# A change to a kernel

A Trainium2 kernel in raw Bass. Each change is traced through the code before it is run; then its result is given, and at the end why.

## The inputs

From the reference program:

~~~python
D_MODEL = 2048
BATCH = 1
SEQ = 256
DEPTH = 2
N_META = 16
HEAD_DIM = 64
SSM_WIDTH = D_MODEL // 2
SSM_GROUP = 16
SSM_GROUPS = SSM_WIDTH // SSM_GROUP
SSM_STATE = 64
FOX_WIDTH = D_MODEL // 4
FOX_HEADS = FOX_WIDTH // HEAD_DIM
DSA_WIDTH = D_MODEL - SSM_WIDTH - FOX_WIDTH
DSA_HEADS = DSA_WIDTH // HEAD_DIM
KV_RANK = D_MODEL // 16
IDX_HEADS = 16
IDX_DIM = 64
TOPK_MAX = 256
ROPE_THETA = 500000.0
ROT_DIM = HEAD_DIM // 4
D_FF = 11 * D_MODEL // 4
CONV_WIDTH = 3
Q_BLOCK = 128
LN_EPS = 1e-5
RMS_EPS = 1e-6
NEG_INF = -1e30
DT_MIN = 0.001
DT_MAX = 0.1
ALPHA = (2.0 * DEPTH) ** 0.25
BETA = (8.0 * DEPTH) ** -0.25
IN_SPLITS = (SSM_WIDTH, FOX_WIDTH, FOX_WIDTH, FOX_WIDTH, FOX_HEADS, DSA_WIDTH, KV_RANK,
             IDX_HEADS * IDX_DIM, IDX_DIM, IDX_HEADS)
IN_WIDTH = sum(IN_SPLITS)
SPLIT_POINTS = tuple(int(s) for s in np.cumsum(IN_SPLITS)[:-1])
GROUP_SPLIT_POINTS = (SSM_WIDTH, SSM_WIDTH + FOX_WIDTH)
kernel_name = 'hybrid_s5_fox_dsa_trunk'
~~~

The reference program's inputs, by name, type and shape:

~~~text
x: float32 [1, 256, 2048]
meta_tokens: float32 [16, 2048]
ln_in_g: float32 [2048]
ln_in_b: float32 [2048]
w_in: float32 [2, 2048, 4312]
ssm_lam_re: float32 [2, 64, 64]
ssm_lam_im: float32 [2, 64, 64]
ssm_log_dt: float32 [2, 64]
ssm_b_re: float32 [2, 64, 64, 16]
ssm_b_im: float32 [2, 64, 64, 16]
ssm_c_re: float32 [2, 64, 16, 64]
ssm_c_im: float32 [2, 64, 16, 64]
ssm_d: float32 [2, 1024]
ssm_glu_w: float32 [2, 1024, 1024]
ssm_glu_b: float32 [2, 1024]
fox_f_bias: float32 [2, 8]
kv_norm_g: float32 [2, 128]
w_kv_up: float32 [2, 128, 1024]
mix_norm_g: float32 [2, 2048]
w_out: float32 [2, 2048, 2048]
ln1_g: float32 [2, 2048]
ln1_b: float32 [2, 2048]
w_up: float32 [2, 2048, 11264]
conv_w: float32 [2, 3, 11264]
conv_b: float32 [2, 11264]
w_down: float32 [2, 5632, 2048]
ln2_g: float32 [2, 2048]
ln2_b: float32 [2, 2048]
~~~

## The kernel

This version passes the check below. Parts that the changes do not touch are left out, as marked.

~~~python
from contextlib import ExitStack
import concourse.bass as bass
import numpy as np
from concourse import mybir
F32 = mybir.dt.float32
F32R = mybir.dt.float32r
ALU = mybir.AluOpType
ACT = mybir.ActivationFunctionType
AX_X = mybir.AxisListType.X
P = 128
D_MODEL, SEQ, N_META, DEPTH = 2048, 256, 16, 2
NT = SEQ + N_META
HEAD = 64
SSM_W, GROUP, STATE = D_MODEL // 2, 16, 64
HEADS = 8
KV_RANK = 128
IDX_HEADS = 16
TOPK = min(256, SEQ // 4)
D_FF = 11 * D_MODEL // 4
ALPHA = (2.0 * DEPTH) ** 0.25
LN_EPS, RMS_EPS = 1e-5, 1e-6
# ... lines 22 to 24 left out
SCALE = HEAD ** -0.5
TWO_PI_LOW = 6.283185
ROUND = 12582912.0
DT = D_MODEL // P
FT = D_FF // P
UT = SSM_W // P
ST = SSM_W // GROUP * STATE // P
MASK_T = 96
QT = [(s, min(MASK_T, NT - s)) for s in range(0, NT, MASK_T)]
NQ = len(QT)
KB = 4
SLOTS = 4
# ... lines 37 to 54 left out
U0, CKV, FFIW, IQ0, DQ0, FK0, FV0, FQ0, IK, PADT = 0, 8, 9, 10, 18, 22, 26, 30, 34, 35
CH = 4
NJ = NT // CH
PW = CH + 1
# ... lines 59 to 64 left out
GATE_STEP = 8
IN_BLOCKS = PHASES["in"][0] * PHASES["in"][1]
CHUNKS = DT // 2
# ... lines 68 to 82 stand in the diff
PARAM = {}
_at = 0
for _name, _cols in (("ln_in_g", DT), ("ln_in_b", DT), ("ln1_g", DEPTH * DT), ("ln1_b", DEPTH * DT),
                     ("ln2_g", DEPTH * DT), ("ln2_b", DEPTH * DT), ("mix_g", DEPTH * DT),
# ... lines 87 to 91 left out
PARAM_COLS = _at
def hybrid_trunk(nc, x, stream, consts, params, ssm_b, ssm_c, w_kv, out):
    with ExitStack() as ctx:
        def sem(name):
            return ctx.enter_context(nc.semaphore(name))
        base = (nc.sbuf_base + 63) // 64 * 64
        cursor = {"at": base}
        def place(name, shape, dt=F32, at=None):
            size = 4 * int(np.prod(shape[1:]))
            where = cursor["at"] if at is None else at
            t = nc.alloc_sbuf_tensor_at(name, shape, dt, offset=where)
            if at is None:
                cursor["at"] += (size + 31) // 32 * 32
            return t, where + (size + 31) // 32 * 32
        h, _ = place("h", [P, DT, NT])
        x_lo, _ = place("x_lo", [P, DT, NT], F32R, at=base)
        raw, _ = place("raw", [P, SLOTS, KB, 2 * P])
        w_hi, _ = place("w_hi", [P, SLOTS, KB, 2 * P], F32R)
        par, _ = place("par", [P, PARAM_COLS])
        ones, _ = place("ones_p", [P, P])
        rstd, _ = place("rstd", [P, NT])
# ... lines 113 to 123 left out
        hsum, _ = place("hsum", [P, 2, NT], at=ffn_end)
        assert e <= nc.sbuf_usable_end, (e, nc.sbuf_usable_end)
        end = nc.sbuf_usable_end
        sq_first, _ = place("sq_first", [P, DT, NT], at=high)
        sq_down, e = place("sq_down", [P, DT, NT], at=w_lo_end)
        assert e <= end, (e, end)
        proj, e = place("proj", [P, 36, NT], at=high)
        kv, e = place("kv", [P, 8, NT], at=e)
        y_lo = [place("gated_lo", [P, UT, NT], F32R, at=e)[0], place("attended_lo", [P, UT, NT], F32R, at=high)[0]]
        in_lo = [place("in_lo_a", [P, SLOTS // 2, KB, 2 * P], F32R, at=e)[0]]
        yssm, e = place("yssm", [P, UT, NT], at=e)
        wkv, e = place("wkv", [P, 1024], at=e)
        cst, e = place("cst", [P, CONST_COLS], at=e)
# ... lines 137 to 156 stand in the diff
        y_hi, e = place("y_hi", [P, DT, NT], F32R, at=y_at)
        b_st, e = place("b_st", [P, UT, 2, 4, GROUP], at=mixer_end)
        c_st, e = place("c_st", [P, UT, 2, 4, GROUP], at=e)
# ... lines 160 to 176 left out
        fgate, e = place("fgate", [8, 2, NT], at=e)
        cum, e = place("cum", [P, NT], F32R, at=max(e, y_at + UT * NT * 4))
        assert y_at + UT * NT * 4 <= e - NT * 4 and e <= end, (e, end)
        ps = ctx.enter_context(nc.psum_tensor("ps", [P, 8, 512], F32))
        def const(name, rows=P, cols=None):
            at, n = CONST[name]
            return cst[0:rows, at:at + (cols or n)]
# ... lines 184 to 197 left out
        def param(name, at, n=1, rows=P):
            o = PARAM[name][0] + at
            return par[0:rows, o:o + n]
        w_loaded = [sem(f"w_loaded{s}") for s in range(SLOTS)]
        block_used = sem("block_used")
        hi_made, in_lo_made, lo_made = sem("hi_made"), sem("in_lo_made"), sem("lo_made")
        psum_free = sem("psum_free")
        x_loaded = [sem(f"x_loaded{c}") for c in range(4)]
        par_loaded, mix_loaded, ones_made = sem("par_loaded"), sem("mix_loaded"), sem("ones_made")
        mean_made, centered, squared, var_made, dev_made = (sem(n) for n in (
            "mean_made", "centered", "squared", "var_made", "dev_made"))
        pivot_made, spread_made = sem("pivot_made"), sem("spread_made")
        h_summed, sq_summed, scaled = sem("h_summed"), sem("sq_summed"), sem("scaled")
        h_made, xhi_made, xlo_made = sem("h_made"), sem("xhi_made"), sem("xlo_made")
        dt_made, freq_made, trig_made, c_made = (sem(n) for n in ("dt_made", "freq_made", "trig_made", "c_made"))
        turns_made, table_made, abs_made, zeroed = (sem(n) for n in ("turns_made", "table_made", "abs_made", "zeroed"))
        abp_made, abt_mm, abt_made, cap_made, k_mm, kexp_made, skip_made = (sem(n) for n in (
            "abp_made", "abt_mm", "abt_made", "cap_made", "k_mm", "kexp_made", "skip_made"))
        p_made, p_read, s_made, y_mm, y_read = (sem(n) for n in ("p_made", "p_read", "s_made", "y_mm", "y_read"))
        gelu_made, sig_made, glu_made, glu_sq, glu_ms, glu_sd, ymul = (sem(n) for n in (
            "gelu_made", "sig_made", "glu_made", "glu_sq", "glu_ms", "glu_sd", "ymul"))
        glu_summed = sem("glu_summed")
        rot_made, roped = sem("rot_made"), sem("roped")
        ckv_sq, ckv_ms, ckv_sd, ckv_normed, kv_mm, kv_made = (sem(n) for n in (
            "ckv_sq", "ckv_ms", "ckv_sd", "ckv_normed", "kv_mm", "kv_made"))
        f_neg, f_exp, f_ln, cum_made = sem("f_neg"), sem("f_exp"), sem("f_ln"), sem("cum_made")
# ... lines 224 to 231 stand in the diff
        prod_made, ghi_made, g_made = sem("prod_made"), sem("ghi_made"), sem("g_made")
        dve_step = sem("dve_step")
        stored = sem("stored")
        block = ctx.enter_context(nc.Block())
        @block.sync
        def _(sp):
# ... lines 238 to 242 left out
            for l in range(DEPTH):
                mixer, gates, ffn = (first_block(l, p) + SLOTS for p in ("in", "glu", "out"))
                end_at = min(first_block(l + 1, "in") + SLOTS, DEPTH * BLOCKS_PER_LAYER)
                for first, last, free, count in ((mixer, gates, in_lo_made, first_low(l, "in")),
                                                 (gates, ffn, block_used, gates - SLOTS),
                                                 (ffn, end_at, lo_made, first_low(l, "out"))):
                    with sp.Fori(0, (last - first) // SLOTS) as it:
                        for b in range(SLOTS):
                            src = stream[bass.ds(it * SLOTS + (first + b), 1), :, :].rearrange("a p (k m) -> p (a k) m", k=KB)
                            sp.wait_ge(free, it * SLOTS + (count + b + 1))
                            sp.dma_start(raw[:, b, :, :], src).then_inc(w_loaded[b], 16)
# ... lines 254 to 258 left out
        def _(pool):
            nc.gpsimd.memset(ones[:, :], 1.0).then_inc(ones_made, 1)
# ... lines 261 to 271 left out
        def _(pe):
# ... lines 273 to 383 left out
            def side_products(l, step, half):
                ropes, kvs = ROPE_STEPS.get(step, ()), KV_STEPS.get(step, ())
                if half < len(ropes):
# ... lines 387 to 395 left out
                    pe.matmul(ps[:, rope_bank(r), 0:NT], const("perm"), rope_tile(r), start=True, stop=True).then_inc(rot_made, 1)
                if step == MS_STEP and half == 1:
# ... lines 398 to 400 left out
                    pe.matmul(ps[:, 7, 0:NT], ones[:, :], side[:, 1, :], start=True, stop=True).then_inc(ckv_ms, 1)
                if half < len(kvs):
# ... lines 403 to 409 left out
                    pe.matmul(ps[:, 7, 0:NT], wkv[:, t * P:(t + 1) * P], proj[:, PADT, :],
                              start=True, stop=True).then_inc(kv_mm, 1)
            def scores(l, n):
                kind, hd, q = n // (HEADS * NQ), n // NQ % HEADS, n % NQ
# ... lines 414 to 425 stand in the diff
                                   start=False, stop=True)
                else:
# ... lines 428 to 455 stand in the diff
                    if n == NQ:
                        pe.wait_ge(roped, ROPES * (l + 1))
                    for t in range(4):
                        src = proj[:, FV0 + t, ks:ks + kn] if n < NQ else kv[:, 4 + t, ks:ks + kn]
                        mm = pe.transpose(ps[0:kn, V_BANKS[n], t * P:t * P + P], src, const("ident"))
                    mm.then_inc(vt_made, 1)
            def index_scores(l, n):
                j, q = n // NQ, n % NQ
                qs, qn = QT[q]
                b = slice(64 * (j % 2), 64 * (j % 2) + 64)
                if n >= 4:
                    pe.wait_ge(idx_relu, l * 48 + n - 3)
                pe.matmul(ps[0:qn, 4 + n % 4, 0:qs + qn], proj[b, IQ0 + j // 2, qs:qs + qn],
                          proj[b, IK, 0:qs + qn], start=True, stop=True).then_inc(idx_mm, 1)
            def gate_group(l, g):
                pe.wait_ge(psum_free, first_group(l, "glu") + g + 1)
                for b in range(2):
                    n = 2 * g + b
                    pe.wait_ge(w_loaded[n % SLOTS], ((first_block(l, "glu") + n) // SLOTS + 1) * 16)
                    for kk in range(KB):
                        for j in range(2):
                            k = b * KB + kk
                            mm = pe.matmul(ps[:, 2 * (g % 2) + j, 0:NT], raw[:, n % SLOTS, kk, j * P:j * P + P],
                                           proj[:, U0 + k, :], start=k == 0, stop=k == 7)
                    mm.then_inc(block_used, 1)
            def output_transposes(l, kind, q):
# ... lines 482 to 489 stand in the diff
                mm.then_inc(yt_mm, 1)
            pe.wait_ge(ones_made, 1)
            first_norm_sums()
            for l in range(DEPTH):
# ... lines 494 to 496 left out
                for step in range(STEPS):
# ... lines 498 to 513 left out
                    else:
# ... lines 515 to 522 left out
                        if more:
                            in_blocks(l, step + 1, (2,))
                        side_products(l, step, 1)
# ... lines 526 to 564 stand in the diff
                pe.wait_ge(psum_free, first_group(l, "out") + 8 + 2)
                layer_norm_sums(ln)
                products(l, "up", x_parts, lambda k: (xlo_made, CHUNKS * ln + k // 2 + 1), LAST_T0[0] if l == DEPTH - 1 else 0)
# ... lines 568 to 572 left out
        def _(act):
            def cast(l, phase, n, loop=0):
# ... lines 575 to 579 left out
                act.activation(w_hi[:, slot, :, :], raw[:, slot, :, :], ACT.Copy).then_inc(hi_made, 1)
            def layer_norm(n, gain, shift):
                if n == 0:
# ... lines 583 to 586 left out
                    act.activation(rstd[:, :], ps[:, 6, 0:NT], ACT.Sqrt, bias=LN_EPS, scale=1.0 / D_MODEL).then_inc(dev_made, 1)
                else:
                    pivot_square(n, 4)
                    act.wait_ge(spread_made, n)
                    act.activation(rstd[:, :], rstd[:, :], ACT.Sqrt, bias=LN_EPS).then_inc(dev_made, 1)
                for c in range(CHUNKS):
                    act.wait_ge(scaled, CHUNKS * n + c + 1)
                    for k in range(2 * c, 2 * c + 2):
                        last = act.activation(h[:, k, :], h[:, k, :], ACT.Identity, bias=param(shift[0], shift[1] + k),
                                              scale=param(gain[0], gain[1] + k))
                    last.then_inc(h_made, 1)
                    if n < 2 * DEPTH:
                        act.wait_ge(h_made, CHUNKS * n + c + 1)
                        act.activation(x_hi[:, 2 * c:2 * c + 2, :], h[:, 2 * c:2 * c + 2, :], ACT.Copy).then_inc(xhi_made, 1)
# ... lines 601 to 608 left out
            for l in range(DEPTH):
# ... lines 610 to 659 left out
                for step in range(STEPS):
                    m = step // 2
                    if step == STEPS - 1:
                        act.wait_ge(y_read, UT * (l + 1))
                        act.activation(proj[:, 0:UT, :], proj[:, 0:UT, :], ACT.Gelu_apprx_tanh).then_inc(gelu_made, 1)
                    if step == MS_STEP + 1:
                        act.wait_ge(ckv_ms, l + 1)
                        act.activation(rstd[:, :], ps[:, 7, 0:NT], ACT.Sqrt, bias=RMS_EPS, scale=1.0 / KV_RANK).then_inc(ckv_sd, 1)
                    if step == GATE_STEP:
                        act.wait_ge(f_neg, l + 1)
                        act.activation(fgate[:, 1, :], fgate[:, 1, :], ACT.Exp).then_inc(f_exp, 1)
                        act.wait_ge(f_exp, l + 1)
                        act.activation(fgate[:, 1, :], fgate[:, 1, :], ACT.Ln, bias=1.0).then_inc(f_ln, 1)
                    kvs = KV_STEPS.get(step, ())
                    for i in range(4):
                        if i % 2 == 0 and kvs:
                            t = kvs[i // 2]
                            act.wait_ge(kv_mm, l * 8 + t + 1)
                            act.activation(kv[:, t, :], ps[:, 7, 0:NT], ACT.Copy).then_inc(kv_made, 1)
# ... lines 679 to 689 left out
                        if i == 3 and step % 2 == 0 and m < UT:
                            read_transposes(m)
# ... lines 692 to 698 stand in the diff
                        for j in range(2):
                            sg = act.activation(yssm[:, 2 * g + j, :], ps[:, 2 * (g % 2) + j, 0:NT], ACT.Sigmoid,
                                                bias=param("glu_b", l * UT + 2 * g + j))
                        sg.then_inc(psum_free, 1)
# ... lines 703 to 732 stand in the diff
                        act.wait_ge(ymul, 2 * l + c + 1)
                    else:
# ... lines 735 to 770 stand in the diff
                high_part(3)
                cast(l, "out", SLOTS - 1)
# ... lines 773 to 778 left out
                layer_norm(ln, ("ln1_g", l * DT), ("ln1_b", l * DT))
                def convolve(g, odd, i=0):
                    n = FT * l + g
                    conv_at = PARAM["conv"][0] + n * 8
                    if isinstance(i, int):
                        src = par_t(conv_at + 8 * i)
                    else:
                        src = par[:, bass.ds(i * 8 + conv_at, 8)]
                    act.activation(cpar[:, odd, :], src, ACT.Copy).then_inc(cpar_made, 1)
                    act.wait_ge(cpar_made, i + n + 1)
                    act.wait_ge(block_used, i * 4 + (first_block(l, "up") + 4 * (g + 1)))
                    for j in range(2):
                        act.activation(conv[:, odd, j, :], ps[:, 2 * odd + j, 0:NT], ACT.Identity,
                                       bias=cpar[:, odd, j:j + 1], scale=cpar[:, odd, 2 + j:3 + j]).then_inc(conv_a, 1)
# ... lines 793 to 817 left out
        def _(dve):
            steps = {"n": 0}
            def mark(ins):
                steps["n"] += 1
                ins.then_inc(dve_step, 1)
                return steps["n"]
            def after(n=None):
                dve.wait_ge(dve_step, steps["n"] if n is None else n)
# ... lines 826 to 983 left out
                dve.scalar_tensor_tensor(out=kexp[:, 0, :, :], in0=const("ident").rearrange("p (e q) -> p e q", e=4),
                                         scalar=param("d_skip", n), in1=kexp[:, 0, :, :], op0=ALU.mult, op1=ALU.add).then_inc(skip_made, 1)
# ... lines 986 to 1013 left out
            for l in range(DEPTH):
# ... lines 1015 to 1107 left out
                        mark(dve.tensor_copy(ident_r[:, :], const("ident", cols=MASK_T)))
                        mark(dve.tensor_copy(causal_r[:, :], const("causal")))
                        mark(dve.tensor_copy(sel_r[:, :], const("sel")))
# ... lines 1111 to 1122 left out
                for step in range(STEPS):
# ... lines 1124 to 1157 left out
                            kernel_skip(l, m)
                    side_work(step, 1)
                    if more:
# ... lines 1161 to 1168 stand in the diff
                    dve.wait_ge(psum_free, first_group(l, "glu") + g + 3)
                    y2 = yssm[:, 2 * g:2 * g + 2, :]
                    dve.tensor_tensor(y2, y2, proj[:, U0 + 2 * g:U0 + 2 * g + 2, :], ALU.mult).then_inc(glu_made, 1)
                for n in range(IDX_HEADS * NQ):
                    j, q = n // NQ, n % NQ
                    qs, qn = QT[q]
                    acc = work[0:qn, 0, q, 0:qs + qn]
                    src, wt = relu[0:qn, n % 4, 0:qs + qn], iw_tok[0:qn, q, 8 + j:9 + j]
                    dve.wait_ge(idx_relu, l * 48 + n + 1)
                    if j == 0:
                        dve.tensor_scalar(acc, src, wt, None, ALU.mult).then_inc(idx_used, 1)
                    else:
# ... lines 1181 to 1193 stand in the diff
                        marks[q] = mark(dve.max(top8[0:qn, q, :], work[0:qn, rnd % 2, q, 0:qs + qn]))
                    for q, (qs, qn) in enumerate(QT):
                        after(marks[q])
                        marks[q] = mark(dve.match_replace(work[0:qn, 1 - rnd % 2, q, 0:qs + qn], top8[0:qn, q, :],
                                                          work[0:qn, rnd % 2, q, 0:qs + qn], TAKEN))
                def sparse_bias():
                    for q, (qs, qn) in enumerate(QT):
                        after(marks[q])
                        marks[q] = mark(dve.tensor_scalar(work[0:qn, 1, q, 0:qs + qn], work[0:qn, 0, q, 0:qs + qn], TAKEN, 1.0,
                                                          ALU.is_equal, ALU.subtract))
                    for q, (qs, qn) in enumerate(QT):
                        after(marks[q])
                        if q:
                            dve.tensor_scalar(dsa_bias[0:qn, q, 0:qs], work[0:qn, 1, q, 0:qs], -NEG, None, ALU.mult)
                        last = dve.scalar_tensor_tensor(out=dsa_bias[0:qn, q, qs:qs + qn], in0=work[0:qn, 1, q, qs:qs + qn],
                                                        scalar=-NEG, in1=const("causal", qn, qn), op0=ALU.mult, op1=ALU.add)
                    last.then_inc(bias_made, 1)
                def output_scale(kind, q):
# ... lines 1212 to 1221 stand in the diff
                    dve.wait_ge(yt_mm, 6 * l + n + 1)
                    for t in range(4):
                        last = dve.tensor_scalar(proj[:, 4 * kind + t, qs:qs + qn], ps[:, Y_BANKS[n], t * MASK_T:t * MASK_T + qn],
                                                 param("mix_g", l * DT + UT + 4 * kind + t), None, ALU.mult)
                        if t == 3:
                            last.then_inc(yt_made, 1)
                def low_y(c):
                    dve.wait_ge(yhi_made, 4 * l + c + 1)
# ... lines 1230 to 1281 stand in the diff
                low_part(l, "out", 0)
                low_part(l, "out", 1)
                for q in range(NQ):
                    output_read(1, q)
                low_part(l, "out", 2)
                low_y(3)
# ... lines 1288 to 1300 left out
                def convolve(g, odd, i=0):
# ... lines 1302 to 1304 left out
                    for tap in (1, 2):
                        if tap == 2:
                            dve.wait_ge(conv1_made, i * 2 + 2 * n + 2)
                        for j in range(2):
                            last = dve.scalar_tensor_tensor(
# ... lines 1310 to 1312 left out
                            if tap == 1:
                                last.then_inc(conv1_made, 1)
                    last.then_inc(psum_free, 1)
# ... lines 1316 to 1352 left out
def constants():
    c = np.zeros((P, CONST_COLS), np.float32)
    def put(name, a):
        at, n = CONST[name]
# ... lines 1357 to 1364 left out
    for m in range(P):
        d = m % HEAD
        if d < rot:
            perm[m + rot // 2 if d < rot // 2 else m - rot // 2, m] = 1.0
            cos[m] = np.cos(ang[d % (rot // 2)])
            sin[m] = np.sin(ang[d % (rot // 2)]) * (-1 if d < rot // 2 else 1)
    put("perm", perm)
    put("rope_c", cos)
# ... lines 1373 to 1382 stand in the diff
    z = np.zeros
    x = feature_major(np.concatenate([i["meta_tokens"], i["x"][0]], 0))
    stream = []
    for l in range(DEPTH):
        w = i["w_in"][l]
        at = np.cumsum([0, 1024, 512, 512, 512, 8, 512, 128, 1024, 64, 16])
        u, fq, fk, fv, ff, dq, ckv, iq, ik, iw = (w[:, at[n]:at[n + 1]] for n in range(10))
        pad = z((D_MODEL, 64 - 24), np.float32)
# ... lines 1391 to 1429 left out
~~~

## The check

Each version is built for the chip and then run in the instruction-level simulator with its race detector on. The run must end, and the outputs must be finite and agree with the reference within bounds. A version can fail by a data race, a semaphore race, a deadlock, NaN or inf, wrong values, a read of memory that it has not written, or a refusal by the build. The simulator fills memory that was never written with NaN and refuses most reads of bytes that still belong to an earlier tile.

## Change 1, to the kernel above

~~~diff
--- before.py
+++ after.py
@@ -68,15 +68,18 @@
 PIVOT = 3 * DT // 4
 LAST_T0 = (N_META - 2, N_META)
 UNITS = 2 * HEADS * NQ
-S_BANKS = (4, 5, 3)
+KT_COLS = [NT - s for s, n in QT]
+KT_PAD = NQ * MASK_T - NT
+KT_AT = [sum(KT_COLS[:c]) + c * KT_PAD for c in range(NQ)]
+M_BANKS = ((0, 1, 2), (4, 5, 6))
+M_ROW = (64, 96)
 V_BANKS = (4, 5, 3, 0, 1, 7)
-Y_BANKS = (1, 2, 1, 4, 5, 6)
-GATE_NORM = 3
-FOX_NORM = UNITS // 2 + 3
+Y_BANKS = (4, 5, 6, 4, 5, 6)
+VH = HEAD + 1
 CONST = {}
 _at = 0
 for _name, _cols in (("ident", P), ("ones", P), ("perm", P), ("rope_c", NT), ("rope_s", NT), ("time", NT),
-                     ("causal", MASK_T), ("sel", 2 * HEADS), ("later", NT // 2)):
+                     ("causal", MASK_T), ("sel", 3 * HEADS), ("later", NT // 2)):
     CONST[_name] = (_at, _cols)
     _at += _cols
 CONST_COLS = _at
@@ -137,20 +140,22 @@
         small, e = place("small", [P, 20, ST], at=e)
         ident_r, e = place("ident_r", [P, MASK_T], F32R, at=e)
         causal_r, e = place("causal_r", [P, MASK_T], F32R, at=e)
-        sel_r, e = place("sel_r", [P, 2 * HEADS], F32R, at=e)
+        sel_r, e = place("sel_r", [P, 3 * HEADS], F32R, at=e)
         mixer_end = e
         sq_out, _ = place("sq_out", [P, DT, NT], at=mixer_end)
-        v_tok, e = place("v_tok", [P, 2, NQ, 512], at=mixer_end)
+        v_tok, e = place("v_tok", [P, 2, NQ, HEADS, VH], at=mixer_end)
         y_tok, e = place("y_tok", [P, 2, NQ, 512], at=e)
-        gate_sq, _ = place("gate_sq", [P, UT, NT], at=e - UT * NT * 4)
-        work, e2 = place("work", [P, 2, NQ, NT], at=e)
-        probs, e2 = place("probs", [P, 3, NT], at=e2)
-        pt, e2 = place("pt", [P, 2, NQ, MASK_T], at=e2)
-        relu, e2 = place("relu", [P, 4, NT], at=e2)
-        dsa_bias, e = place("dsa_bias", [P, NQ, NT], F32R, at=e2)
+        gate_sq, _ = place("gate_sq", [P, UT, NT], at=e - NQ * 512 * 4)
+        relu, e = place("relu", [P, 4, NT], at=e)
+        work, e = place("work", [P, 2, NQ, NT], at=e)
+        probs, e = place("probs", [P, 2, sum(KT_COLS) + NQ * KT_PAD], at=e)
+        dsa_bias, e = place("dsa_bias", [P, NQ, NT], F32R, at=e)
         top8, e = place("top8", [P, NQ, 8], at=e)
         iw_tok, e = place("iw_tok", [P, NQ, 32], at=e)
-        stat, e = place("stat", [P, 5, 8], at=e)
+        decays, e = place("decays", [P, NQ, HEADS], at=e)
+        peaks, e = place("peaks", [P, 2, NQ, HEADS], at=e)
+        dens, e = place("dens", [P, 2, NQ], at=e)
+        stat, e = place("stat", [P, 2, 8], at=e)
         attention_end = e
         y_at = (end - DT * NT * 4) // 32 * 32
         assert e <= y_at and w_lo_end <= y_at
@@ -224,8 +229,8 @@
         vt_made, v_made = sem("vt_made"), sem("v_made")
         iwt_made, iw_made = sem("iwt_made"), sem("iw_made")
         idx_mm, idx_relu, idx_used, bias_made = sem("idx_mm"), sem("idx_relu"), sem("idx_used"), sem("bias_made")
-        score_made, max_made, prob_made, ptr_made, pt_made, o_made, den_made, o_read = (sem(n) for n in (
-            "score_made", "max_made", "prob_made", "ptr_made", "pt_made", "o_made", "den_made", "o_read"))
+        score_made, max_made, peak_mm, peak_made, turned, prob_made, o_made, o_read = (sem(n) for n in (
+            "score_made", "max_made", "peak_mm", "peak_made", "turned", "prob_made", "o_made", "o_read"))
         ysq, ysd, ynorm, yt_mm, yt_made = (sem(n) for n in ("ysq", "ysd", "ynorm", "yt_mm", "yt_made"))
         yhi_made, ylo_made = sem("yhi_made"), sem("ylo_made")
         cpar_made, conv_a, conv1_made, gate_made = sem("cpar_made"), sem("conv_a"), sem("conv1_made"), sem("gate_made")
@@ -414,12 +419,11 @@
                 qs, qn = QT[q]
                 ke = qs + qn
                 b = slice(64 * (hd % 2), 64 * (hd % 2) + 64)
-                s = ps[0:qn, S_BANKS[n % 3], 0:ke]
+                s = ps[0:qn, M_BANKS[kind][n % 3], 0:ke]
                 if n >= 3:
-                    pe.wait_ge(prob_made, l * 48 + n - 2)
+                    pe.wait_ge(max_made, l * UNITS + n - 2)
                 if kind == 0:
                     pe.matmul(s, proj[b, FQ0 + hd // 2, qs:ke], proj[b, FK0 + hd // 2, 0:ke], start=True, stop=False)
-                    pe.matmul(s, cum[:, qs:ke], sel_r[:, hd:hd + 1].to_broadcast([P, ke]), start=False, stop=False)
                     pe.matmul(s, sel_r[:, HEADS + hd:HEADS + hd + 1].to_broadcast([P, qn]), cum[:, 0:ke],
                               start=False, stop=False)
                     mm = pe.matmul(s[:, qs:ke], ident_r[0:qn, 0:qn], causal_r[0:qn, 0:qn],
@@ -428,28 +432,56 @@
                     pe.matmul(s, proj[b, DQ0 + hd // 2, qs:ke], kv[b, hd // 2, 0:ke], start=True, stop=False)
                     mm = pe.matmul(s, ident_r[0:qn, 0:qn], dsa_bias[0:qn, q, 0:ke], start=False, stop=True)
                 mm.then_inc(score_made, 1)
-            def prob_transposes(l, n):
-                q = n % NQ
-                qs, qn = QT[q]
-                pe.wait_ge(prob_made, l * 48 + n + 1)
-                if n >= 1:
-                    pe.wait_ge(pt_made, l * 48 + n)
-                for c in range(q + 1):
-                    ks, kn = QT[c]
-                    at = (q - c) * MASK_T
-                    mm = pe.transpose(ps[0:kn, 6, at:at + qn], probs[0:qn, n % 3, ks:ks + kn], const("ident", qn, qn))
-                mm.then_inc(ptr_made, 1)
-            def weighted_values(l, n):
-                kind, hd, q = n // (HEADS * NQ), n // NQ % HEADS, n % NQ
-                qs, qn = QT[q]
-                pe.wait_ge(pt_made, l * 48 + n + 1)
-                if n >= 1:
-                    pe.wait_ge(o_read, l * 48 + n)
-                for c in range(q + 1):
-                    ks, kn = QT[c]
-                    mm = pe.matmul(ps[0:qn, 7, 0:HEAD], pt[0:kn, n % 2, q - c, 0:qn],
-                                   v_tok[0:kn, kind, c, hd * HEAD:hd * HEAD + HEAD], start=c == 0, stop=c == q)
+            def peak_transposes(l, kind):
+                pe.wait_ge(max_made, l * UNITS + (kind + 1) * HEADS * NQ)
+                if kind:
+                    pe.wait_ge(o_read, 2 * HEADS * l + HEADS)
+                for q, (qs, qn) in enumerate(QT):
+                    mm = pe.transpose(ps[0:HEADS, 7, qs:qs + qn], peaks[0:qn, kind, q, :], const("ident", qn, qn))
+                mm.then_inc(peak_mm, 1)
+            def turned_scores(l, kind, hd):
+                u = kind * HEADS + hd
+                b = slice(64 * (hd % 2), 64 * (hd % 2) + 64)
+                keys, queries = (proj[:, FK0 + hd // 2, :], proj[:, FQ0 + hd // 2, :]) if kind == 0 else (
+                    kv[:, hd // 2, :], proj[:, DQ0 + hd // 2, :])
+                row = sel_r[:, 2 * HEADS * kind + hd:2 * HEADS * kind + hd + 1]
+                for c, (ks, kn) in enumerate(QT):
+                    piece = 2 * u + min(c, 1)
+                    at = KT_COLS[1] if c == 2 else 0
+                    s = ps[0:kn, 4 + piece % 3, at:at + KT_COLS[c]]
+                    if piece >= 3 and c < 2:
+                        pe.wait_ge(prob_made, 4 * HEADS * l + piece - 2)
+                    pe.matmul(s, keys[b, ks:ks + kn], queries[b, ks:NT], start=True, stop=False)
+                    pe.matmul(s, row.to_broadcast([P, kn]), cum[:, ks:NT], start=False, stop=False)
+                    if kind == 0:
+                        mm = pe.matmul(s[:, 0:kn], causal_r[0:kn, 0:kn], ident_r[0:kn, 0:kn], start=False, stop=True)
+                    else:
+                        for q in range(c, NQ):
+                            qs, qn = QT[q]
+                            mm = pe.matmul(s[:, qs - ks:qs - ks + qn], dsa_bias[0:qn, q, ks:ks + kn], ident_r[0:qn, 0:qn],
+                                           start=False, stop=q == NQ - 1)
+                    if c != 1:
+                        mm.then_inc(turned, 1)
+            def weighted_values(l, kind, hd):
+                u = kind * HEADS + hd
+                pe.wait_ge(prob_made, 4 * HEADS * l + 2 * u + 2)
+                pe.wait_ge(o_read, 2 * HEADS * l + u)
+                if hd == 0:
+                    pe.wait_ge(peak_made, 2 * l + kind + 1)
+                for q, (qs, qn) in enumerate(QT):
+                    for c in range(q + 1):
+                        ks, kn = QT[c]
+                        at = KT_AT[c] + qs - ks
+                        mm = pe.matmul(ps[0:MASK_T, 7, q * VH:(q + 1) * VH], probs[0:kn, hd % 2, at:at + MASK_T],
+                                       v_tok[0:kn, kind, c, hd, :], start=c == 0, stop=c == q)
                 mm.then_inc(o_made, 1)
+            def attend(l, kind):
+                pe.wait_ge(peak_made, 2 * l + kind + 1)
+                for hd in range(HEADS + 1):
+                    if hd < HEADS:
+                        turned_scores(l, kind, hd)
+                    if hd:
+                        weighted_values(l, kind, hd - 1)
             def transpose_values(l):
                 for n in range(2 * NQ):
                     ks, kn = QT[n % NQ]
@@ -482,8 +514,6 @@
                 n = kind * NQ + q
                 qs, qn = QT[q]
                 pe.wait_ge(ynorm, 6 * l + n + 1)
-                if n == 2:
-                    pe.wait_ge(yt_made, 6 * l + 1)
                 for t in range(4):
                     mm = pe.transpose(ps[:, Y_BANKS[n], t * MASK_T:t * MASK_T + qn],
                                       y_tok[0:qn, kind, q, t * P:t * P + P], const("ident", qn, qn))
@@ -526,39 +556,39 @@
                         if more:
                             in_blocks(l, step + 1, (3,))
                 pe.wait_ge(y_read, UT * (l + 1))
+                pe.wait_ge(cum_made, l + 1)
                 for q, (qs, qn) in enumerate(QT):
-                    mm = pe.transpose(ps[0:qn, 6, 32 * q:32 * q + 24], proj[0:24, FFIW, qs:qs + qn], const("ident", 24, 24))
+                    pe.transpose(ps[0:qn, 6, 32 * q:32 * q + 24], proj[0:24, FFIW, qs:qs + qn], const("ident", 24, 24))
+                    mm = pe.transpose(ps[0:qn, 6, 32 * q + 24:32 * q + 32], fgate[0:8, 1, qs:qs + qn], const("ident", 8, 8))
                 mm.then_inc(iwt_made, 1)
                 transpose_values(l)
                 pe.wait_ge(iw_made, l + 1)
+                for n in range(48):
+                    if n in (0, 1, 3):
+                        pe.wait_ge(v_made, 6 * l + (1, 2, 2, 6)[n])
+                    index_scores(l, n)
+                for n in range(HEADS * NQ):
+                    scores(l, n)
+                pe.wait_ge(gelu_made, l + 1)
+                pe.wait_ge(max_made, l * UNITS + HEADS * NQ)
                 for g in range(4):
-                    for n in range(12 * g, 12 * g + 12):
-                        if n in (0, 1, 3):
-                            pe.wait_ge(v_made, 6 * l + (1, 2, 2, 6)[n])
-                        index_scores(l, n)
-                    if g == 0:
-                        pe.wait_ge(v_made, 6 * (l + 1))
-                        pe.wait_ge(gelu_made, l + 1)
                     gate_group(l, g)
                 pe.wait_ge(idx_relu, 48 * (l + 1))
-                pe.wait_ge(cum_made, l + 1)
+                peak_transposes(l, 0)
+                attend(l, 0)
+                pe.wait_ge(glu_summed, l + 1)
                 pe.wait_ge(psum_free, first_group(l, "glu") + 4 + 2)
-                for n in range(UNITS + 3):
-                    if n == UNITS // 2:
-                        pe.wait_ge(bias_made, l + 1)
-                    if n < UNITS:
-                        scores(l, n)
-                    if 2 <= n < UNITS + 2:
-                        prob_transposes(l, n - 2)
-                    if n >= 3:
-                        weighted_values(l, n - 3)
-                    if n == GATE_NORM:
-                        pe.wait_ge(glu_summed, l + 1)
-                        for j in range(2):
-                            mm = pe.matmul(ps[:, 0, 0:NT], ones[:, :], gate_sq[:, 6 + j, :], start=j == 0, stop=j == 1)
-                        mm.then_inc(glu_ms, 1)
-                    if FOX_NORM + 8 <= n < FOX_NORM + 11:
-                        output_transposes(l, 0, n - FOX_NORM - 8)
+                for j in range(2):
+                    mm = pe.matmul(ps[:, 0, 0:NT], ones[:, :], gate_sq[:, j, :], start=j == 0, stop=j == 1)
+                mm.then_inc(glu_ms, 1)
+                pe.wait_ge(bias_made, l + 1)
+                for n in range(HEADS * NQ, UNITS):
+                    scores(l, n)
+                for q in range(NQ):
+                    output_transposes(l, 0, q)
+                peak_transposes(l, 1)
+                pe.wait_ge(yt_made, 6 * l + 3)
+                attend(l, 1)
                 for q in range(NQ):
                     output_transposes(l, 1, q)
                 products(l, "out", lambda k: (y_hi[:, k, :], y_lo[k // UT][:, k % UT, :]), lambda k: (ylo_made, 4 * l + k // 4 + 1))
@@ -692,7 +722,8 @@
                 for n in range(6):
                     kn = QT[n % NQ][1]
                     act.wait_ge(vt_made, 6 * l + n + 1)
-                    act.activation(v_tok[0:kn, n // NQ, n % NQ, :], ps[0:kn, V_BANKS[n], :], ACT.Copy).then_inc(v_made, 1)
+                    act.activation(v_tok[0:kn, n // NQ, n % NQ, :, 0:HEAD], ps[0:kn, V_BANKS[n], :].rearrange("p (a d) -> p a d", d=HEAD),
+                                   ACT.Copy).then_inc(v_made, 1)
                 def gate_out(g):
                     if g < 4:
                         act.wait_ge(block_used, first_block(l, "glu") + 2 * (g + 1))
@@ -703,30 +734,49 @@
                     if g:
                         act.wait_ge(glu_made, 4 * l + g)
                         act.activation(gate_sq[:, 2 * g - 2:2 * g, :], yssm[:, 2 * g - 2:2 * g, :], ACT.Square).then_inc(glu_sq, 1)
-                for g in range(4):
-                    for n in range(12 * g, 12 * g + 12):
-                        qs, qn = QT[n % NQ]
-                        act.wait_ge(idx_mm, l * 48 + n + 1)
-                        if n >= 4:
-                            act.wait_ge(idx_used, l * 48 + n - 3)
-                        act.activation(relu[0:qn, n % 4, 0:qs + qn], ps[0:qn, 4 + n % 4, 0:qs + qn], ACT.Relu,
-                                       scale=SCALE).then_inc(idx_relu, 1)
+                for n in range(48):
+                    qs, qn = QT[n % NQ]
+                    act.wait_ge(idx_mm, l * 48 + n + 1)
+                    if n >= 4:
+                        act.wait_ge(idx_used, l * 48 + n - 3)
+                    act.activation(relu[0:qn, n % 4, 0:qs + qn], ps[0:qn, 4 + n % 4, 0:qs + qn], ACT.Relu,
+                                   scale=SCALE).then_inc(idx_relu, 1)
+                for g in range(5):
                     gate_out(g)
-                gate_out(4)
+                def negate_peaks(kind):
+                    act.wait_ge(peak_mm, 2 * l + kind + 1)
+                    act.activation(cum[M_ROW[kind]:M_ROW[kind] + HEADS, :], ps[0:HEADS, 7, 0:NT], ACT.Copy,
+                                   scale=-1.0).then_inc(peak_made, 1)
+                def exponentials(kind, hd):
+                    u = kind * HEADS + hd
+                    if u >= 2:
+                        act.wait_ge(o_made, 2 * HEADS * l + u - 1)
+                    for c, (ks, kn) in enumerate(QT):
+                        piece = 2 * u + min(c, 1)
+                        at = KT_COLS[1] if c == 2 else 0
+                        if c < 2:
+                            act.wait_ge(turned, 4 * HEADS * l + piece + 1)
+                        p, src = probs[0:kn, hd % 2, KT_AT[c]:KT_AT[c] + KT_COLS[c]], ps[0:kn, 4 + piece % 3, at:at + KT_COLS[c]]
+                        if kind == 0:
+                            last = act.activation(p, src, ACT.Exp, bias=decays[0:kn, c, hd:hd + 1], scale=SCALE)
+                        else:
+                            last = act.activation(p, src, ACT.Exp, scale=SCALE)
+                        if c != 1:
+                            last.then_inc(prob_made, 1)
                 def output_squares(kind, q):
                     n = 6 * l + NQ * kind + q
                     qn = QT[q][1]
-                    act.wait_ge(o_read, l * UNITS + (kind + 1) * UNITS // 2 - (NQ - 1 - q))
+                    act.wait_ge(o_read, 2 * HEADS * l + (kind + 1) * HEADS)
                     if n:
                         act.wait_ge(ysq, n)
                     act.activation(relu[0:qn, 0:2, 0:256], y_tok[0:qn, kind, q, :].rearrange("p (a b) -> p a b", a=2), ACT.Square,
-                                   accum_out=stat[0:qn, 3, NQ * kind + q:NQ * kind + q + 1]).then_inc(ysq, 1)
+                                   accum_out=stat[0:qn, 0, NQ * kind + q:NQ * kind + q + 1]).then_inc(ysq, 1)
                 def output_deviations(kind):
                     act.wait_ge(ysq, 6 * l + NQ * (kind + 1))
                     for q in range(NQ):
                         n = NQ * kind + q
                         qn = QT[q][1]
-                        act.activation(stat[0:qn, 4, n:n + 1], stat[0:qn, 3, n:n + 1], ACT.Sqrt, bias=RMS_EPS,
+                        act.activation(stat[0:qn, 1, n:n + 1], stat[0:qn, 0, n:n + 1], ACT.Sqrt, bias=RMS_EPS,
                                        scale=1.0 / 512).then_inc(ysd, 1)
                 def high_part(c):
                     if c < 2:
@@ -735,36 +785,23 @@
                         act.wait_ge(yt_made, 6 * l + NQ * (c - 1))
                     src = yssm[:, 4 * c:4 * c + 4, :] if c < 2 else proj[:, 4 * c - 8:4 * c - 4, :]
                     act.activation(y_hi[:, 4 * c:4 * c + 4, :], src, ACT.Copy).then_inc(yhi_made, 1)
-                for n in range(UNITS + 3):
-                    if n < UNITS:
-                        qs, qn = QT[n % NQ]
-                        act.wait_ge(max_made, l * UNITS + n + 1)
-                        if n >= 3:
-                            act.wait_ge(ptr_made, l * UNITS + n - 2)
-                        act.activation(probs[0:qn, n % 3, 0:qs + qn], ps[0:qn, S_BANKS[n % 3], 0:qs + qn], ACT.Exp,
-                                       bias=stat[0:qn, 0, n % 4:n % 4 + 1], scale=SCALE,
-                                       accum_out=stat[0:qn, 1, n % 4:n % 4 + 1]).then_inc(prob_made, 1)
-                    if n >= 3:
-                        m = n - 3
-                        kind, hd, q = m // (HEADS * NQ), m // NQ % HEADS, m % NQ
-                        qn = QT[q][1]
-                        act.wait_ge(den_made, l * UNITS + m + 1)
-                        act.wait_ge(o_made, l * UNITS + m + 1)
-                        act.activation(y_tok[0:qn, kind, q, hd * HEAD:(hd + 1) * HEAD], ps[0:qn, 7, 0:HEAD], ACT.Copy,
-                                       scale=stat[0:qn, 2, m % 4:m % 4 + 1]).then_inc(o_read, 1)
-                    if n == GATE_NORM + 2:
-                        act.wait_ge(glu_ms, l + 1)
-                        act.activation(rstd[:, :], ps[:, 0, 0:NT], ACT.Sqrt, bias=RMS_EPS, scale=1.0 / SSM_W).then_inc(glu_sd, 1)
-                    if n in (GATE_NORM + 9, GATE_NORM + 13):
-                        high_part((n - GATE_NORM - 9) // 4)
-                    if FOX_NORM <= n < FOX_NORM + NQ:
-                        output_squares(0, n - FOX_NORM)
-                    if n == FOX_NORM + 4:
-                        output_deviations(0)
-                    if n == FOX_NORM + 13:
+                negate_peaks(0)
+                for hd in range(HEADS):
+                    exponentials(0, hd)
+                for q in range(NQ):
+                    output_squares(0, q)
+                output_deviations(0)
+                act.wait_ge(glu_ms, l + 1)
+                act.activation(rstd[:, :], ps[:, 0, 0:NT], ACT.Sqrt, bias=RMS_EPS, scale=1.0 / SSM_W).then_inc(glu_sd, 1)
+                negate_peaks(1)
+                for hd in range(HEADS):
+                    exponentials(1, hd)
+                    if hd in (1, 3):
+                        high_part((hd - 1) // 2)
+                    if hd == 5:
                         high_part(2)
-                    if n >= UNITS:
-                        output_squares(1, n - UNITS)
+                for q in range(NQ):
+                    output_squares(1, q)
                 output_deviations(1)
                 for n in range(SLOTS - 1):
                     cast(l, "out", n)
@@ -1161,8 +1198,12 @@
                         low_part(l, "in", 4 * (step + 2) + 3)
                 dve.wait_ge(iwt_made, l + 1)
                 for q, (qs, qn) in enumerate(QT):
+                    dve.tensor_scalar(decays[0:qn, q, :], ps[0:qn, 6, 32 * q + 24:32 * q + 32], -1.0, None, ALU.mult)
                     last = dve.tensor_scalar(iw_tok[0:qn, q, 0:24], ps[0:qn, 6, 32 * q:32 * q + 24], IDX_HEADS ** -0.5, None,
                                              ALU.mult)
+                mark(dve.tensor_copy(v_tok[:, :, :, :, HEAD:VH].rearrange("p k c h o -> p (k c) (h o)"),
+                                     ones[:, 0:2 * NQ * HEADS].rearrange("p (a b) -> p a b", b=HEADS)))
+                mark(dve.memset(probs[:, :, :], 1.0))
                 last.then_inc(iw_made, 1)
                 dve.wait_ge(iw_made, l + 1)
                 def gate_apply(g):
@@ -1181,13 +1222,27 @@
                         dve.wait_ge(idx_used, l * 48 + n - 2)
                         dve.scalar_tensor_tensor(out=acc, in0=src, scalar=wt, in1=acc, op0=ALU.mult,
                                                  op1=ALU.add).then_inc(idx_used, 1)
-                    if n % 12 == 11:
-                        gate_apply(n // 12)
                 dve.wait_ge(idx_used, 48 * (l + 1))
                 marks = []
                 for q, (qs, qn) in enumerate(QT):
                     d = work[0:qn, 0, q, qs:qs + qn]
                     marks.append(mark(dve.tensor_tensor(d, d, const("causal", qn, qn), ALU.add)))
+                def maxima(kind):
+                    for n in range(kind * HEADS * NQ, (kind + 1) * HEADS * NQ):
+                        hd, q = n // NQ % HEADS, n % NQ
+                        qs, qn = QT[q]
+                        dve.wait_ge(score_made, l * UNITS + n + 1)
+                        dve.reduce_max(peaks[0:qn, kind, q, hd:hd + 1], ps[0:qn, M_BANKS[kind][n % 3], 0:qs + qn],
+                                       AX_X).then_inc(max_made, 1)
+                def normalise(kind, hd):
+                    u = kind * HEADS + hd
+                    dve.wait_ge(o_made, 2 * HEADS * l + u + 1)
+                    o = ps[0:MASK_T, 7, 0:NQ * VH].rearrange("p (q d) -> p q d", d=VH)
+                    den = dens[0:MASK_T, hd % 2, :]
+                    mark(dve.reciprocal(den.unsqueeze(2), o[:, :, HEAD:VH]))
+                    after()
+                    dve.tensor_tensor(y_tok[0:MASK_T, kind, :, hd * HEAD:(hd + 1) * HEAD], o[:, :, 0:HEAD],
+                                      den.unsqueeze(2).to_broadcast([MASK_T, NQ, HEAD]), ALU.mult).then_inc(o_read, 1)
                 def top_scores(rnd):
                     for q, (qs, qn) in enumerate(QT):
                         after(marks[q])
@@ -1212,10 +1267,10 @@
                     n = kind * NQ + q
                     qn = QT[q][1]
                     dve.wait_ge(ysd, 6 * l + n + 1)
-                    mark(dve.reciprocal(stat[0:qn, 4, n:n + 1], stat[0:qn, 4, n:n + 1]))
+                    mark(dve.reciprocal(stat[0:qn, 1, n:n + 1], stat[0:qn, 1, n:n + 1]))
                     after()
                     y = y_tok[0:qn, kind, q, :]
-                    dve.tensor_scalar(y, y, stat[0:qn, 4, n:n + 1], None, ALU.mult).then_inc(ynorm, 1)
+                    dve.tensor_scalar(y, y, stat[0:qn, 1, n:n + 1], None, ALU.mult).then_inc(ynorm, 1)
                 def output_read(kind, q):
                     n = kind * NQ + q
                     qs, qn = QT[q]
@@ -1230,52 +1285,37 @@
                     src = yssm[:, 4 * c:4 * c + 4, :] if c < 2 else proj[:, 4 * c - 8:4 * c - 4, :]
                     dve.tensor_tensor(y_lo[c // 2][:, 4 * (c % 2):4 * (c % 2) + 4, :], src, y_hi[:, 4 * c:4 * c + 4, :].bitcast(F32),
                                       ALU.subtract).then_inc(ylo_made, 1)
-                for n in range(UNITS + 2):
-                    if n < UNITS:
-                        qs, qn = QT[n % NQ]
-                        dve.wait_ge(score_made, l * UNITS + n + 1)
-                        mark(dve.reduce_max(stat[0:qn, 0, 4 + n % 4:5 + n % 4], ps[0:qn, S_BANKS[n % 3], 0:qs + qn], AX_X))
-                        after()
-                        dve.tensor_scalar(stat[0:qn, 0, n % 4:n % 4 + 1], stat[0:qn, 0, 4 + n % 4:5 + n % 4], -SCALE, None,
-                                          ALU.mult).then_inc(max_made, 1)
-                    if n >= 2:
-                        m = n - 2
-                        q = m % NQ
-                        qn = QT[q][1]
-                        dve.wait_ge(ptr_made, l * UNITS + m + 1)
-                        if m >= 2:
-                            dve.wait_ge(o_made, l * UNITS + m - 1)
-                        dve.tensor_copy(pt[0:MASK_T, m % 2, 0:q + 1, 0:qn],
-                                        ps[0:MASK_T, 6, 0:NQ * MASK_T].rearrange("p (c t) -> p c t", c=NQ)[:, 0:q + 1, 0:qn]
-                                        ).then_inc(pt_made, 1)
-                        dve.reciprocal(stat[0:qn, 2, m % 4:m % 4 + 1], stat[0:qn, 1, m % 4:m % 4 + 1]).then_inc(den_made, 1)
-                    if n == 1:
-                        dve.wait_ge(glu_sq, 4 * (l + 1))
-                        mark(dve.tensor_tensor(gate_sq[:, 4:8, :], gate_sq[:, 4:8, :], gate_sq[:, 0:4, :], ALU.add))
-                        after()
-                        dve.tensor_tensor(gate_sq[:, 6:8, :], gate_sq[:, 6:8, :], gate_sq[:, 4:6, :], ALU.add).then_inc(glu_summed, 1)
-                    if n % 3 == 2 and n // 3 < TOPK // 8:
-                        top_scores(n // 3)
-                    if n == 3 * (TOPK // 8) - 1:
+                maxima(0)
+                for g in range(4):
+                    top_scores(g)
+                    gate_apply(g)
+                dve.wait_ge(glu_sq, 4 * (l + 1))
+                mark(dve.tensor_tensor(gate_sq[:, 0:4, :], gate_sq[:, 0:4, :], gate_sq[:, 4:8, :], ALU.add))
+                after()
+                dve.tensor_tensor(gate_sq[:, 0:2, :], gate_sq[:, 0:2, :], gate_sq[:, 2:4, :], ALU.add).then_inc(glu_summed, 1)
+                for hd in range(HEADS):
+                    if 4 + hd < TOPK // 8:
+                        top_scores(4 + hd)
+                    if 4 + hd == TOPK // 8:
                         sparse_bias()
-                    if n == GATE_NORM + 3:
-                        dve.wait_ge(glu_sd, l + 1)
-                        mark(dve.reciprocal(rstd[:, :], rstd[:, :]))
-                        after()
-                    if GATE_NORM + 4 <= n < GATE_NORM + 12:
-                        k = n - GATE_NORM - 4
-                        last = dve.scalar_tensor_tensor(out=yssm[:, k, :], in0=yssm[:, k, :], scalar=param("mix_g", l * DT + k),
-                                                        in1=rstd[:, :], op0=ALU.mult, op1=ALU.mult)
-                        if k % 4 == 3:
-                            last.then_inc(ymul, 1)
-                    if n in (GATE_NORM + 13, GATE_NORM + 17):
-                        low_y((n - GATE_NORM - 13) // 4)
-                    if FOX_NORM + 6 <= n < FOX_NORM + 9:
-                        output_scale(0, n - FOX_NORM - 6)
-                    if FOX_NORM + 9 <= n < FOX_NORM + 12:
-                        output_read(0, n - FOX_NORM - 9)
-                    if n == FOX_NORM + 15:
-                        low_y(2)
+                    normalise(0, hd)
+                maxima(1)
+                for q in range(NQ):
+                    output_scale(0, q)
+                for q in range(NQ):
+                    output_read(0, q)
+                dve.wait_ge(glu_sd, l + 1)
+                mark(dve.reciprocal(rstd[:, :], rstd[:, :]))
+                after()
+                for k in range(UT):
+                    last = dve.scalar_tensor_tensor(out=yssm[:, k, :], in0=yssm[:, k, :], scalar=param("mix_g", l * DT + k),
+                                                    in1=rstd[:, :], op0=ALU.mult, op1=ALU.mult)
+                    if k % 4 == 3:
+                        last.then_inc(ymul, 1)
+                for hd in range(HEADS):
+                    normalise(1, hd)
+                    if hd in (2, 4, 6):
+                        low_y(hd // 2 - 1)
                 for q in range(NQ):
                     output_scale(1, q)
                 dve.wait_ge(ynorm, 6 * (l + 1))
@@ -1373,10 +1413,11 @@
     put("rope_s", sin)
     put("time", np.tile(np.arange(NT) - NT // 2, (P, 1)))
     put("causal", np.where(np.arange(MASK_T)[None, :] <= np.arange(MASK_T)[:, None], 0.0, NEG))
-    sel = np.zeros((40, 2 * HEADS))
+    sel = np.zeros((P, 3 * HEADS))
     put("later", np.tile(np.arange(2 * NJ) % NJ > 0, (P, 1)))
-    for part in (slice(0, HEADS), slice(32, 32 + HEADS)):
-        sel[part] = np.concatenate([np.eye(HEADS), -np.eye(HEADS)], 1) / SCALE
+    eye = np.eye(HEADS)
+    sel[64:64 + HEADS, 0:HEADS] = sel[96:96 + HEADS, 2 * HEADS:] = eye
+    sel[0:HEADS, HEADS:2 * HEADS] = sel[32:32 + HEADS, HEADS:2 * HEADS] = -eye / SCALE
     put("sel", sel)
     return c
 def lay_out(i):
~~~

### Trace

1. Hunks in order.
 - Constants: `KT_COLS`, `KT_AT`, `M_BANKS`, `M_ROW`, `Y_BANKS`, `VH` = 65; `sel` widens to 24 columns.
 - Placement: `v_tok` gets a 65th column, `gate_sq` moves up, `probs` becomes [P, 2, 576], and `decays`, `peaks`, `dens` are new.
 - Semaphores: `peak_mm`, `peak_made`, `turned` are new.
 - PE: `scores` only feeds maxima. PE: `peak_transposes`, `turned_scores`, `attend` are new, `weighted_values` is rewritten, and the loop is reordered.
 - ACT: `negate_peaks` writes `cum`; `exponentials` is new; `high_part` moves to heads 1, 3, 5 of kind 1.
 - DVE: `decays`, ones column, memset of `probs`, `maxima`, `normalise`.
 - Host: rows 64 and 96 of `sel`.

2. Shapes. `QT` = (0,96), (96,96), (192,80), so `KT_COLS` = 272, 176, 80, `KT_PAD` = 16 and `KT_AT` = 0, 288, 480. Does the 96-wide stationary slice leave written memory? For q=2 it covers 192:288, 384:480 and 480:576, and its last 16 columns are pad. `dve.memset(probs[:, :, :], 1.0)` fills the pad and the exponentials never write it. Output rows 80:96 get a sum of ones times v over a positive denominator, so they are finite.

3. Space in bytes after `mixer_end`. New: 12480+12288+4352+6528+4608+3264+96+384+96+192+32+64 = 44384. Old: 12288+12288+6528+3264+2304+4352+3264+96+384+160 = 44928. The attention area shrinks by 544, while `cst` and `sel_r` move `mixer_end` by 32 each. The `y_at` assert keeps holding.

4. `gate_sq` starts 6144 below the end of `y_tok`, is 8704 long, and so covers `y_tok` kind 1 and 2560 bytes of `relu`. Can a square land on a live `relu`? `gate_out(1)` waits for `glu_made`, which DVE issues after `wait_ge(idx_used, 48 * (l + 1))`. Can `output_squares(0, q)` hit live `gate_sq`? It waits for `o_read` 16l+8, behind both gate additions on DVE, and the PE sum reads only planes 0:2 (2176 bytes), in `y_tok` kind 1. `normalise(1, 0)` comes after `glu_sd`, hence after that sum. Clean.

5. Ones and memset. `iw_made` is attached to `last`, which precedes both DVE writes, so it does not cover them. PE later waits for `max_made` 48l+24, raised by reductions behind those writes in the strict FIFO of DVE. That covers `v_tok` at PE and, through `turned`, `probs` at ACT.

6. Score banks. Kind 0 uses 0, 1, 2; unit n writes bank n%3 after `max_made` ≥ 48l+n-2, the reader of n-3. `gate_group` follows `max_made` +24. Kind 1 uses 4, 5, 6 after `weighted_values(0, 7)` waited for `prob_made` 32l+16. Whether bank 2 is free before the first `scores` rests on left-out lines; bank 3, the other bank of a group pair, was already rewritten in `transpose_values`.

7. Turned banks. Head u gives pieces 2u and 2u+1; c=2 shares the bank of c=1 at columns 176:256. Its start clears has-written bits, not data (the Trainium skill, PSUM page), and c=1 has finished accumulating. Increments are two per head. Piece 3 waits for `prob_made` 1, a middle piece 17 for 15, the last, 31, for 29. `probs` slot reuse waits for `o_made` u-1. Bank 7 passes through `o_read` 16l+u. No cycle appears.

8. Algebra. `causal_r` as stationary against identity yields the transposed mask. `sel` column hd selects row 64+hd and column 16+hd row 96+hd. A rounded peak is common to a query's keys, so it cancels. `decays` rests on `fgate[:, 1]` holding the cumulative sum; the scan is left out, and the new `cum_made` wait orders the read.

9. New reader of `cum`. Before, kind 1 did not touch `cum`. Now every `turned_scores(l, 1, hd)` runs `pe.matmul(s, row.to_broadcast([P, kn]), cum[:, ks:NT], ...)` over all 128 partitions. Who else owns those bytes? `y_hi` lies at `y_at`, 17408 bytes. `cum` lies at `max(e, y_at + UT * NT * 4)`, that is at or above `y_at`+8704. Planes 0:8 of `y_hi` end exactly there, so `high_part(0)` and `high_part(1)` are clear. `high_part(2)` writes planes 8:12, bytes 8704 to 13056 from `y_at`.

10. Where does `max` resolve? The chain before `fgate` is partly left out. If its e passes `y_at`+13056, `cum` escapes plane 11. The explicit `max` with the first half of `y_hi` is needed only when e falls short of `y_at`+8704, which would put `cum` (1088 bytes) exactly on plane 8. This is likely, not proven.

11. Order on that placement, l=0. ACT runs `exponentials(1, 5)` (u=13, pieces 26 and 27, `prob_made` to 28), then `high_part(2)`, whose only printed wait is `yt_made` 3, met before `attend(0, 1)`. PE for head 6 waits for `prob_made` 26 and 27 only, and piece 30 of head 7 waits for 28. All these can run beside `high_part(2)`. Nothing makes ACT wait for the last `cum` reads: `turned` seen so far covers head 5. Piece 31 waits for 29, behind `high_part(2)`, so it would read `y_hi` bytes as the peak row. The old kernel cast this part at n=40, in kind 1, when `cum` had no reader.

12. `negate_peaks(1)` also writes `cum`. It waits for `peak_mm` 2l+2, issued after all kind 0 reads on PE, and kind 1 readers wait for `peak_made`. `M_ROW` 64 and 96 are quadrant starts. This write closes.

13. Weighing: banks, counters, padding and space close. The one open place is ACT's `high_part(2)` against PE's reads of `cum` for heads 6 and 7, dependent on a left-out offset that the `max` suggests is the overlapping one. The forecast is a data race there, met before any wrong number; if the SSM chain reaches high enough, the version passes.

Verdict before the run: it fails with a data race (chance of passing: 42 in 100).

### Result

The version passed the check. It also gave the right result on a Trainium2 chip.

## Why change 1 passed

A near version produced NaN or inf:

~~~text
NonfiniteError: dens_91 has 1024 nonfinite elements, 5.555555555555555%
~~~

From that version to this one:

~~~diff
--- before.py
+++ after.py
@@ -70,5 +70,6 @@
 UNITS = 2 * HEADS * NQ
 KT_COLS = [NT - s for s, n in QT]
-KT_AT = [sum(KT_COLS[:c]) for c in range(NQ)]
+KT_PAD = NQ * MASK_T - NT
+KT_AT = [sum(KT_COLS[:c]) + c * KT_PAD for c in range(NQ)]
 M_BANKS = ((0, 1, 2), (4, 5, 6))
 M_ROW = (64, 96)
@@ -148,5 +149,5 @@
         relu, e = place("relu", [P, 4, NT], at=e)
         work, e = place("work", [P, 2, NQ, NT], at=e)
-        probs, e = place("probs", [P, 2, sum(KT_COLS)], at=e)
+        probs, e = place("probs", [P, 2, sum(KT_COLS) + NQ * KT_PAD], at=e)
         dsa_bias, e = place("dsa_bias", [P, NQ, NT], F32R, at=e)
         top8, e = place("top8", [P, NQ, 8], at=e)
@@ -472,5 +473,5 @@
                         ks, kn = QT[c]
                         at = KT_AT[c] + qs - ks
-                        mm = pe.matmul(ps[0:qn, 7, q * VH:(q + 1) * VH], probs[0:kn, hd % 2, at:at + qn],
+                        mm = pe.matmul(ps[0:MASK_T, 7, q * VH:(q + 1) * VH], probs[0:kn, hd % 2, at:at + MASK_T],
                                        v_tok[0:kn, kind, c, hd, :], start=c == 0, stop=c == q)
                 mm.then_inc(o_made, 1)
@@ -1203,4 +1204,5 @@
                 mark(dve.tensor_copy(v_tok[:, :, :, :, HEAD:VH].rearrange("p k c h o -> p (k c) (h o)"),
                                      ones[:, 0:2 * NQ * HEADS].rearrange("p (a b) -> p a b", b=HEADS)))
+                mark(dve.memset(probs[:, :, :], 1.0))
                 last.then_inc(iw_made, 1)
                 dve.wait_ge(iw_made, l + 1)
~~~

`normalise` reads all 96 rows of three query blocks, `ps[0:MASK_T, 7, 0:NQ * VH]`, though the last block has 80 queries. `ps[0:MASK_T, 7, q * VH:(q + 1) * VH]` with `at:at + MASK_T` makes the matmul write rows 80:96 too. The extra stationary columns for q=2 are 272:288, 464:480 and 560:576. `KT_PAD` reserves them, no exponential writes them, and `dve.memset(probs[:, :, :], 1.0)` fills them. Each pad row thus gets a positive denominator, the sum over 272 ones.

The near version wrote only `ps[0:qn, 7, ...]`. Its message counts 1024 = 16 rows × 64 columns, and 5.555…% is 1024 of 18432 = 96 × 3 × 64, the broadcast of `den`. That matches exactly rows 80:96 of the last block. Their reciprocals came from bank contents that no product of this head had written. Whether those were NaN, or zeros giving inf, the message does not say. The rule comes from the code and the message: a reciprocal that is read over 96 rows must be finite in all 96, whether or not later code uses them. The near version on a chip: not run.

The trace in hindsight. Step 2 closed the real risk correctly. Steps 9 to 11 and 13 led the forecast astray. Step 10 took `max(e, y_at + UT * NT * 4)` as a sign that `cum` sits on plane 8 of `y_hi`. A `max` only sets a floor and does not say which argument wins, so "likely" had no basis.

The printed assert, `y_at + UT * NT * 4 <= e - NT * 4 and e <= end`, allows `cum` anywhere in the upper half of `y_hi`. Planes 12:16, from `y_at`+13056, are written only by `high_part(3)`, after the attention reads. Step 10 did name this escape, then step 13 ranked the race above it. The detector's pass makes an address clear of planes 8:12 likely; it is not proved by a printed sum.

The race argument of step 11 is sound only if the addresses overlap: `high_part(2)` indeed has no wait on the last reads of `cum`. The passing version shows no such race. The byte totals of step 3 and the counts of step 7 recount correctly.

To carry over. When one batched read replaces reads of ragged blocks, check that the producer writes every padded row from initialised operands. Treat a `max` in a placement as a lower bound, and do not forecast a race from an overlap it merely permits.
